# A change to a kernel

A Trainium2 kernel in raw Bass. Each change is traced through the code before it is run; then its result is given, and at the end why.

## The inputs

From the reference program:

~~~python
D_MODEL = 1024
BATCH = 1
SEQ = 512
DEPTH = 1
DEC_BATCH = 8
DEC_SEQ = 4
PAST_LEN = 4096
PAGE_SIZE = 128
MLA_HEADS = 8
QK_NOPE = 64
QK_ROPE = 32
V_HEAD = 64
Q_LORA = 256
KV_LORA = 128
FOX_HEADS = 8
FOX_HEAD_DIM = 64
FOX_W = FOX_HEADS * FOX_HEAD_DIM
MIX_WIDTH = MLA_HEADS * V_HEAD + FOX_W
IN_SIZES = (Q_LORA, KV_LORA, QK_ROPE, FOX_W, FOX_W, FOX_W, FOX_HEADS)
N_IN = sum(IN_SIZES)
IN_SPLITS = tuple(int(v) for v in np.cumsum(IN_SIZES)[:-1])
N_GROUPS = 4
EXPERTS_PER_GROUP = 8
TOP_K = 2
D_EXPERT = 256
Q_BLOCK = 128
ROPE_THETA = 10000.0
EPS = 1e-6
NEG = -1e30
MLA_SCALE = (QK_NOPE + QK_ROPE) ** -0.5
FOX_SCALE = FOX_HEAD_DIM ** -0.5
kernel_name = "hymba_mla_fox_hier_moe_step"
~~~

The reference program's inputs, by name, type and shape:

~~~text
x_prompt: float32 [1, 512, 1024]
x_sample: float32 [8, 4, 1024]
cache_mla_latent: float32 [320, 1, 128, 128]
cache_mla_krope: float32 [320, 1, 128, 32]
cache_fox_k: float32 [320, 1, 128, 8, 64]
cache_fox_v: float32 [320, 1, 128, 8, 64]
cache_fox_logf: float32 [320, 1, 128, 8]
page_table: int32 [8, 32]
c_prompt: float32 [1, 1024]
c_sample: float32 [8, 1024]
w_ada: float32 [1, 1024, 6144]
b_ada: float32 [1, 6144]
g_pre_mix: float32 [1, 1024]
g_post_mix: float32 [1, 1024]
g_pre_ffn: float32 [1, 1024]
g_post_ffn: float32 [1, 1024]
w_in: float32 [1, 1024, 1960]
b_forget: float32 [1, 8]
g_q_lora: float32 [1, 256]
g_kv_lora: float32 [1, 128]
w_uq: float32 [1, 256, 8, 96]
w_uk: float32 [1, 8, 128, 64]
w_uv: float32 [1, 8, 128, 64]
w_o: float32 [1, 1024, 1024]
w_group_router: float32 [1, 1024, 4]
b_group_router: float32 [1, 4]
w_expert_router: float32 [1, 1024, 4, 8]
b_expert_router: float32 [1, 4, 8]
w_gate: float32 [1, 4, 8, 1024, 256]
w_up: float32 [1, 4, 8, 1024, 256]
w_down: float32 [1, 4, 8, 256, 1024]
~~~

## The kernel

This version passes the check below. Parts that the changes do not touch are left out, as marked.

~~~python
from contextlib import ExitStack
import numpy as np
import concourse.bass as bass
from concourse import mybir
F32 = mybir.dt.float32
I32 = mybir.dt.int32
U32 = mybir.dt.uint32
ALU = mybir.AluOpType
ACT = mybir.ActivationFunctionType
AX = mybir.AxisListType
P = 128
D = 1024
KD = D // P
SEQ, NB, NS = 512, 8, 4
RS = NB * NS
PT = SEQ // P
NT = PT + 1
TOK = SEQ + RS
H = 8
QL, KL, R, NOPE, VH, FD = 256, 128, 32, 64, 64, 64
# ... lines 21 to 32 left out
KB = 1 - (CAP - TOK) // OB
OVER = 2 * TOK // (CAP + 1)
SLOTS = EXP * CAP + OVER * OB
EMPTY = 8192.0
EPS = 1e-6
NEG = -1e30
MLA_SCALE = (NOPE + R) ** -0.5
# ... lines 40 to 45 stand in the diff
        where[name] = (at, a.shape[1])
        at += a.shape[1]
        parts.append(a.astype(np.float32))
    return np.concatenate(parts, axis=1), where
def constants():
    p = np.arange(P)
# ... lines 52 to 55 left out
    tab["negtri"] = -1.0 * np.concatenate([p[:, None] <= p[None, :], np.ones((P, SEQ - P))], axis=1)
# ... lines 57 to 59 left out
    g, hh = p // HQ, (p % HQ) // NS
    tab["spread"] = np.concatenate(
        [(j[:, None] == CJ * c + g[None, :]) & (h[:, None] == hh[None, :]) for c in range(4)], axis=1)
    tab["mod32"] = (p[:, None] % HQ) == (p[None, :] % HQ)
    half = R // 2
    inv = np.power(np.float32(10000.0), (-np.arange(half, dtype=np.float32) / np.float32(half)))
    pos = np.zeros((P, NT), np.float32)
    pos[:, :PT] = (np.arange(SEQ).reshape(PT, P)).T
# ... lines 68 to 75 left out
    m = np.zeros((P, HQ))
# ... lines 77 to 79 left out
    m[:HQ] = np.tile(np.where(np.arange(NS)[None, :] <= (np.arange(HQ) % NS)[:, None], 0.0, NEG), (1, 2))
# ... lines 81 to 103 left out
    def bank(self, name):
        return self.at[name] % 2
# ... lines 106 to 113 left out
def layer(nc, a, o, cst, where, h2_rows, slot_rows, y_rows, cst2, where2):
    U = Units(LOOP_UNITS)
    with ExitStack() as ctx:
        ps = ctx.enter_context(nc.psum_tensor("ps", [P, 4096], F32))
        used = [0]
        def region(n):
            used[0] += n
            return ctx.enter_context(nc.sbuf_tensor(f"region{used[0]}", [P, n], F32))
# ... lines 122 to 126 left out
        def split(v, **k):
            (key, n), = k.items()
            return v.rearrange(f"p (a {key}) -> p a {key}", **k)
        s = {}
        def sem(name):
            if name not in s:
                s[name] = ctx.enter_context(nc.semaphore(name))
            return s[name]
        def bank(i, n=512):
            return ps[:, 512 * i:512 * i + n]
# ... lines 137 to 142 left out
        hT = split(sb(KD * TOK, HT0), b=TOK)
        G = sb(2 * D)
        modT = split(sb(4 * KD * 9), b=9)
# ... lines 146 to 166 left out
        bfg, brt = vec[:, QL + KL:QL + KL + H], vec[:, QL + KL + H:]
        st = sb(40)
        idx = sb(NB * (NC + 1) + 16)
        SCR = (region(52900 - used[0]), 0)
# ... lines 171 to 173 left out
        xn = [sb(D, plus(R2, 6144)), sb(D, plus(R2, 7168))]
# ... lines 175 to 216 left out
        qa_b, qr_b = lp(HQ), lp(HQ)
# ... lines 218 to 221 left out
        pnT = lp(2 * HQ)
        m2, mn, bia = lp(2), lp(2), lp(2)
        mx4 = vec[:, 0:2 * 160]
        sm, smn, rin = lp(2), lp(2), lp(2)
        Osb = lfT
        nm, psm, prc = lp(8), lp(8), lp(8)
        consts1 = lp(4)
        wo = split(sb(KD * D, SCR), b=D)
        gb = sb(D, plus(SCR, 8192))
# ... lines 231 to 236 stand in the diff
        rtmp = [sb(NT * 8, plus(rt0, 340 + 40 * i)) for i in range(8)]
        EW = plus(SCR, 15400)
        wgu = [split(sb(KD * 2 * F, at), b=2 * F) for at in (ZF0, QA0, SCR, plus(SCR, 6144))]
        wdn = [split(sb(2 * D, at), b=D) for at in (plus(ZF0, 4096), EW, plus(SCR, 4096), plus(SCR, 10240))]
        hg = [sb(D, plus(EW, 2048)), sb(D, plus(EW, 3072))]
        gu_s, act_s = sb(GW, plus(EW, 4096)), split(sb(2 * CAP, plus(EW, 4480)), b=CAP)
        actT = split(sb(2 * CAP, plus(EW, 4672)), b=CAP)
        hgT = split(sb(KD * CAP, HT0), b=CAP)
        ysb = [sb(D, plus(HT0, D)), sb(D, plus(HT0, 2 * D))]
        pair = [[sb(D, plus(SCR, D * (2 * t + j)) if t < PT else plus(ZF0, D * j)) for j in range(2)] for t in range(NT)]
        ysum = [sb(D, plus(ZF0, 4 * D)), sb(D, plus(ZF0, 5 * D))]
        qflat = qr.rearrange("p t n -> p (t n)")
        pick = [split(qflat[:, 160 * j:160 * j + 160], b=EXP) for j in range(2)]
        both, place, yplace, scr32 = [split(qflat[:, 160 * j:160 * j + 160], b=EXP) for j in range(2, 6)]
# ... lines 251 to 264 left out
        KIND_F, KIND_M = 0, 1
        block = ctx.enter_context(nc.Block())
        rows = [P] * PT + [RS]
# ... lines 268 to 272 left out
        def _(sp):
            sp.dma_start(ctab, cst).then_inc(sem("const_in"), 16)
            sp.dma_start(c9[0:1, :], a["c_prompt"]).then_inc(sem("c_in"), 16)
            sp.dma_start(c9[1:1 + NB, :], a["c_sample"]).then_inc(sem("c_in"), 16)
            w_ada = a["w_ada"][0].rearrange("(k p) n -> p k n", p=P)
            for n in range(12):
# ... lines 279 to 281 left out
                if n == 0:
                    sp.dma_start(b9[0:9, :], a["b_ada"].broadcast_to([9, 6 * D])).then_inc(sem("g_in"), 16)
                    for i, nme in enumerate(names):
                        sp.dma_start(g9[0:9, i, :], a[nme].broadcast_to([9, D])).then_inc(sem("g_in"), 16)
                    for ap, nme in ((gq, "g_q_lora"), (gkv, "g_kv_lora"), (bfg, "b_forget"), (brt[:, 0:NG], "b_group_router")):
                        sp.dma_start(ap, a[nme].broadcast_to([P, ap.shape[1]])).then_inc(sem("vec_in"), 16)
                    sp.dma_start(brt[:, NG:36], a["b_expert_router"].rearrange("l g e -> l (g e)").broadcast_to([P, 32])).then_inc(sem("vec_in"), 16)
                    sp.dma_start(x[:, 0:PT, :], a["x_prompt"][0].rearrange("(t p) n -> p t n", p=P)).then_inc(sem("rows_in"), 16)
                    sp.wait_ge(sem("x_zeroed"), 1)
# ... lines 291 to 302 left out
            sp.wait_ge(sem("modT"), 1)
# ... lines 304 to 317 left out
            for b in range(NB):
# ... lines 319 to 323 left out
            for i in range(4):
                sp.wait_ge(sem("fox_pv"), NC * (NB - 1) + 5 + i)
                sp.dma_start(wo[:, 2 * i:2 * i + 2, :], w_o[:, 2 * i:2 * i + 2, :]).then_inc(sem("wo_in"), 16)
# ... lines 327 to 330 left out
            sp.wait_ge(sem("mixT_a"), PT)
            sp.wait_ge(sem("mixT_d"), PT)
            sp.dma_start(x[:, 0:PT, :], a["x_prompt"][0].rearrange("(t p) n -> p t n", p=P)).then_inc(sem("rows_in"), 16)
            sp.wait_ge(sem("x_zeroed"), 2)
            sp.dma_start(x[0:RS, PT, :], a["x_sample"].rearrange("b s n -> (b s) n")).then_inc(sem("rows_in"), 16)
            sp.dma_start(wr[:, :, 0:NG], a["w_group_router"][0].rearrange("(k p) g -> p k g", p=P)).then_inc(sem("wr_in"), 16)
            sp.dma_start(wr[:, :, NG:36], a["w_expert_router"][0].rearrange("(k p) g e -> p k (g e)", p=P)).then_inc(sem("wr_in"), 16)
            wg = a["w_gate"].rearrange("l g e (k p) f -> (l g e) p k f", p=P)
            wu = a["w_up"].rearrange("l g e (k p) f -> (l g e) p k f", p=P)
            wd = a["w_down"].rearrange("l g e (k p) n -> (l g e) p k n", p=P)
            def load_expert(e, q, done):
                for src, dst in ((wg, wgu[q][:, :, 0:F]), (wu, wgu[q][:, :, F:2 * F]), (wd, wdn[q][:, :, :])):
                    sp.dma_start(dst, src[bass.ds(e, 1)].rearrange("e p k f -> (e p) k f")).then_inc(done, 16)
            for q in range(2):
# ... lines 345 to 352 stand in the diff
            with sp.Fori(1, EXP // 4) as i:
                for q in range(4):
                    sp.wait_ge(sem("down"), 4 * i + q - 3)
                    load_expert(4 * i + q, q, sem(f"ew_in{q}"))
            sp.wait_ge(sem("olist"), 1)
            flag = sp.value_load(olisti[0:1, OVER:OVER + 1], min_val=0, max_val=OVER)
            with sp.If(flag > 0):
                sp.wait_ge(sem("down"), EXP)
                for m in range(OVER):
# ... lines 362 to 364 left out
                    load_expert(e, 0, sem("ew_in0"))
                    for half in range(2):
                        n = 2 * m + half
                        if n:
                            sp.wait_ge(sem("y_over"), 16 * n)
                        at = EXP * CAP + OB * m + half * (OB - CAP)
# ... lines 371 to 373 left out
            for t in range(NT):
                if t >= 3:
                    sp.wait_ge(sem(f"pair_in{t % 3}"), 32)
                for j in range(2):
                    sp.dma_start(pair[t][j][0:rows[t], :], y_rows[j * TOK + t * P:j * TOK + t * P + rows[t], :]).then_inc(sem(f"pair_in{t % 3}"), 16)
            for t in range(NT):
                sp.wait_ge(sem("y_done"), t + 1)
                dst = o["y_prompt"][0, t * P:(t + 1) * P, :] if t < PT else o["y_sample"].rearrange("b s n -> (b s) n")
                sp.dma_start(dst, x[0:rows[t], t, :]).then_inc(sem("y_out"), 16)
            sp.wait_ge(sem("y_out"), 16 * NT)
        @block.gpsimd
        def _(pool):
            pool.memset(x[:, PT, :], 0.0).then_inc(sem("x_zeroed"), 1)
# ... lines 387 to 395 left out
            pool.tensor_scalar(basef, basef, float(QPP), C["quarter"], ALU.mult, ALU.add).then_inc(sem("idx"), 1)
# ... lines 397 to 400 left out
            for c in range(NC):
                pool.tensor_scalar(c_idx[:, c * NB:(c + 1) * NB], basef, float(NC), float(c), ALU.mult, ALU.add).then_inc(sem("idx"), 1)
# ... lines 403 to 405 left out
            pool.wait_ge(sem("modT"), 1)
# ... lines 407 to 418 left out
            for b in range(NB):
# ... lines 420 to 423 left out
                for n in range(2 * NC):
# ... lines 425 to 438 left out
                    gather(flat(slot[n % 4]), fk_rows if n < NC else fv_rows,
                           c_idx[:, c * NB + b:c * NB + b + 1], sem(f"slot{n % 4}"))
            pool.wait_ge(sem("mixT_d"), PT)
            pool.wait_ge(sem("mixT_a"), PT)
            pool.memset(x[:, PT, :], 0.0).then_inc(sem("x_zeroed"), 1)
            pool.wait_ge(sem("loop_done"), 3)
            for q in range(2):
                pool.memset(hg[q], 0.0).then_inc(sem("x_zeroed"), 1)
# ... lines 447 to 460 left out
            pool.tensor_scalar(tokf, tabf, float(TOK), -float(TOK), ALU.is_ge, ALU.mult).then_inc(sem("placei"), 1)
            pool.wait_ge(sem("placei"), 2)
            pool.tensor_tensor(tokf, tokf, tabf, ALU.add).then_inc(sem("placei"), 1)
# ... lines 464 to 467 left out
            pool.wait_ge(sem("x_zeroed"), 4)
            pool.wait_ge(sem("h2_out0"), 48)
            pool.wait_ge(sem("h2_out1"), 32)
# ... lines 471 to 491 left out
            with pool.If(flag > 0):
                for n in range(2 * OVER):
                    pool.wait_ge(sem("ocol_in"), 16 * (n + 1))
                    pool.tensor_scalar(otokf, ocolf, float(TOK), -float(TOK), ALU.is_ge, ALU.mult).then_inc(sem("placei"), 1)
                    pool.wait_ge(sem("placei"), 5 + 4 * n + 1)
                    pool.tensor_tensor(otokf, otokf, ocolf, ALU.add).then_inc(sem("placei"), 1)
# ... lines 498 to 508 left out
        def _(act):
            act.wait_ge(sem("c_in"), 32)
            act.activation(cs9[0:9, :], c9[0:9, :], ACT.Silu).then_inc(sem("cs"), 1)
            def norm_stats(v):
                for t in range(NT):
                    if t:
                        act.wait_ge(sem("sq"), NT * v + t)
                    act.activation(ps[:, 0:D], x[:, t, :], ACT.Square, accum_out=st[:, t:t + 1]).then_inc(sem("sq"), 1)
                act.wait_ge(sem("ms"), v + 1)
                act.activation(st[:, 0:NT], st[:, 0:NT], ACT.Sqrt).then_inc(sem("rt"), 1)
            def modulate(v):
                for t in range(PT):
                    act.wait_ge(sem("xn_used"), NT * v + t + 1)
# ... lines 522 to 527 stand in the diff
            norm_stats(0)
            act.wait_ge(sem("modT"), 1)
            modulate(0)
            for n in range(0, 20, 2):
                act.wait_ge(sem("z_ps"), n + 1)
                if n == 0:
                    act.wait_ge(sem("z_zero"), 2)
                i, t = n // NT, n % NT
                d = zdst(i, t)
                act.activation(d, bank(n % 4)[0:rows[t], 0:d.shape[1]], ACT.Copy).then_inc(sem("z_a"), 1)
            act.wait_ge(sem("z_d"), 10)
            act.wait_ge(sem("z_a"), 10)
            for t in range(NT):
                if t:
                    act.wait_ge(sem("lsq"), 2 * t)
                act.activation(bank(6, 256), zc[:, t, 0:QL], ACT.Square, accum_out=st[:, 10 + t:11 + t]).then_inc(sem("lsq"), 1)
                act.activation(bank(7, 128), zc[:, t, QL:QL + KL], ACT.Square, accum_out=st[:, 15 + t:16 + t]).then_inc(sem("lsq"), 1)
            act.wait_ge(sem("lms"), 2)
            act.activation(st[:, 10:20], st[:, 10:20], ACT.Sqrt).then_inc(sem("lrt"), 1)
            act.wait_ge(sem("forget_d"), 1)
            act.activation(tmp[1].rearrange("p a b -> p (a b)")[:, 0:NT * H], tmp[1].rearrange("p a b -> p (a b)")[:, 0:NT * H], ACT.Exp, scale=-1.0).then_inc(sem("forget_a"), 1)
# ... lines 549 to 552 left out
            for b in range(NB):
# ... lines 554 to 558 left out
                def k_copy(j):
# ... lines 560 to 563 left out
                    act.activation(kTs[:, (c % 2) * CJ + j % CJ, :], tb, ACT.Copy).then_inc(*took(("k", j)))
                def lat_copy(c):
                    tb = take(("lat", c))
                    act.wait_ge(sem("mla_scored"), b * NC + max(c - 1, 0))
                    act.activation(latTs[c % 2], tb, ACT.Copy).then_inc(*took(("lat", c)))
                def exps(k, dst):
                    act.wait_ge(sem(f"bias{k}"), b + 1)
                    act.wait_ge(sem("pv_done1"), b)
                    act.wait_ge(sem("pn_free"), b)
                    sc = MLA_SCALE if k == KIND_M else 1.0
                    act.activation(dst, ps[:, 1024 * k:1024 * k + 1024], ACT.Exp, bias=bia[:, k:k + 1], scale=sc,
                                   accum_out=sm[:, k:k + 1]).then_inc(sem(f"exp{k}"), 1)
                    act.activation(PN[0:HQ, NS * k:NS * k + NS], SN[0:HQ, k, :], ACT.Exp, bias=bia[0:HQ, k:k + 1],
                                   scale=sc, accum_out=smn[0:HQ, k:k + 1]).then_inc(sem(f"exp{k}"), 1)
                def p_exp(i):
# ... lines 579 to 582 left out
                    act.activation(Pp[i % 2][:, 0:n], bank(i % 2, n), ACT.Exp, bias=nm[:, i:i + 1],
                                   scale=MLA_SCALE if i % 2 == KIND_M else 1.0, accum_out=psm[:, i:i + 1]).then_inc(sem("p_exp"), 1)
                def pt_copy(m):
# ... lines 586 to 589 left out
                    act.activation(ptp[m % 2][:, 0:n], tb[:, 0:n], ACT.Copy).then_inc(*took(("pt", m)))
                def half_copy(name, dst, done):
                    tb = take(name)
                    act.wait_ge(sem(done), b)
                    act.activation(dst, tb, ACT.Copy).then_inc(*took(name))
                for j in range(0, NJ, 2):
                    k_copy(j)
                    if j == 8:
                        act.wait_ge(sem("p_scored"), 8 * b)
                        act.activation(qa_h, qabsT[:, bass.ds(b, 1), 0:SEQ].rearrange("p a n -> p (a n)"), ACT.Copy).then_inc(sem("p_staged"), 1)
                    if j == 12:
                        act.activation(fqk_h[:, :, 0:FD], zf[:, 0:PT, bass.ds(b * FD, FD)], ACT.Copy, scale=FOX_SCALE).then_inc(sem("p_staged"), 1)
                        act.activation(fqk_h[:, :, FD:2 * FD], zf[:, 0:PT, bass.ds(b * FD + FW, FD)], ACT.Copy).then_inc(sem("p_staged"), 1)
                    if j == 16:
                        act.activation(qr_h[:, :, :], qr[:, 0:PT, bass.ds(b * R, R)], ACT.Copy).then_inc(sem("p_staged"), 1)
# ... lines 605 to 607 left out
                act.activation(fqTa[0:FD, :], tb[0:FD, :], ACT.Copy).then_inc(sem("fq"), 1)
                act.activation(fkTa[0:FD, :], tb[FD:2 * FD, :], ACT.Copy).then_inc(*took("fqk"))
                lat_copy(4)
                tb = take("cv")
                act.activation(cv[:, :, :], split(tb[:, 0:PT * VH], b=VH), ACT.Copy).then_inc(*took("cv"))
# ... lines 613 to 626 left out
                p_exp(6)
                p_exp(7)
                pt_copy(6)
            act.wait_ge(sem("p_exp"), 8 * NB)
            act.wait_ge(sem("p_o"), 8 * NB)
            act.drain().then_inc(sem("loop_done"), 1)
# ... lines 633 to 660 stand in the diff
                    act.wait_ge(sem("a_ps"), n)
                act.activation(gu_s, bank(2, GW), ACT.Copy).then_inc(sem("gu_taken"), 1)
            def act_gate(n):
                act.wait_ge(sem("a_ps"), n + 1)
                if not (isinstance(n, int) and n == 0):
                    act.wait_ge(sem("a_taken"), n)
# ... lines 667 to 672 left out
            def y_main(dst):
                return act.activation(split(dst[0:CAP, 0:DW], b=DW // 2), split(ps[0:CAP, 2048:3072], b=512)[:, :, 0:DW // 2], ACT.Copy)
# ... lines 675 to 687 left out
            with act.If(flag > 0):
                act.wait_ge(sem("y_out1"), 16 * (EXP // 2))
                act.wait_ge(sem("y_out0"), 16 * (EXP // 2))
                for n in range(2 * OVER):
                    act.wait_ge(sem("gu"), EXP + n + 1)
                    act.activation(gu_s, bank(2, GW), ACT.Copy).then_inc(sem("gu_taken"), 1)
# ... lines 694 to 700 left out
            for t in range(NT):
                r = rows[t]
                act.wait_ge(sem("ysum"), t + 1)
                act.activation(pair[t][0][0:r, :], ysum[t % 2][0:r, :], ACT.Square, accum_out=st[0:r, 30 + t:31 + t]).then_inc(sem("row_sq"), 1)
                act.wait_ge(sem("row_ms"), NT + t + 1)
                act.activation(st[0:r, 30 + t:31 + t], st[0:r, 30 + t:31 + t], ACT.Sqrt).then_inc(sem("row_rt"), 1)
        @block.tensor
        def _(pe):
            def mm(out, l, r, start=True, stop=True):
                return pe.matmul(out, l, r, start=start, stop=stop, skip_group_check=True)
            def tr(out, in_):
                return pe.transpose(out, in_, ident[0:in_.shape[0], 0:in_.shape[0]])
# ... lines 713 to 731 left out
            def hbank(t):
                return ps[:, 2048 + (t % 2) * 1024:2048 + (t % 2) * 1024 + 1024]
            def norm_transpose(v, xb):
                for t in range(NT):
                    pe.wait_ge(sem("xn"), NT * v + t + 1)
                    if t >= 2:
                        pe.wait_ge(sem(f"hT_a{v}"), 4 * (t - 1))
                        pe.wait_ge(sem(f"hT_d{v}"), 4 * (t - 1))
                    r = rows[t]
                    for k in range(KD):
                        l = tr(hbank(t)[:, k * P:k * P + r], xb[t % 2][0:r, k * P:(k + 1) * P])
                    l.then_inc(sem("xn_used"), 1)
                pe.wait_ge(sem(f"hT_a{v}"), 4 * PT)
                pe.wait_ge(sem(f"hT_d{v}"), 4 * PT + 2)
            pe.wait_ge(sem("modT"), 1)
# ... lines 747 to 835 left out
            for b in range(NB):
# ... lines 837 to 923 left out
                def max_rows(k):
# ... lines 925 to 929 left out
                    tr(misc[0:1, 160:192], mn[0:HQ, k:k + 1]).then_inc(sem(f"mrow{k}"), 1)
# ... lines 931 to 1050 left out
                for j in range(NJ):
                    q = j % CJ
                    mm(O[HQ * q:HQ * q + HQ, P:2 * P], ptM[:, j * HQ:(j + 1) * HQ], lat[:, j, :], j < CJ, j >= NJ - CJ and q > 0)
                mm(O[0:HQ, P:2 * P], pnT[0:NS, HQ:2 * HQ], cnew[0:NS, :], False, True).then_inc(sem("pv_done1"), 1)
# ... lines 1055 to 1057 left out
                given("of", tr(tb[:, 0:P], Osb[:, 0:P]))
                tb = give("om")
                given("om", mm(tb[:, 0:HQ], Osb[:, P:2 * P], C["mod32"][:, 0:HQ]))
            pe.wait_ge(sem("p_o"), 8 * NB)
# ... lines 1062 to 1066 left out
            for t in range(PT):
                if t >= 2:
                    pe.wait_ge(sem("mixT_a"), t - 1)
                    pe.wait_ge(sem("mixT_d"), t - 1)
                for k in range(KD):
                    l = tr(bank(2 * (t % 2) + k // 4)[:, (k % 4) * P:(k % 4 + 1) * P], mixn[:, t, k * P:(k + 1) * P])
                    if k % 4 == 3:
                        l.then_inc(sem("mixT_ps"), 1)
            def gate_rows(v):
                for half in range(2):
                    mm(bank(4 + half), C["sel_prompt"][0:9, :], G[0:9, v * D + half * 512:v * D + half * 512 + 512])
                    l = mm(bank(6 + half)[0:RS, :], C["sel_sample"][0:9, :], G[0:9, v * D + half * 512:v * D + half * 512 + 512])
                l.then_inc(sem("gb_ps"), 1)
# ... lines 1080 to 1114 stand in the diff
                    w = C["negtri"][:, 0:P] if u == t else C["negtri"][:, P:2 * P]
                    l = mm(cnt_ps[:, t, :], w, both[:, u, :], u == 0, u == min(t, NT - 1))
            l.then_inc(sem("cnt_ps"), 1)
            pe.wait_ge(sem("routing"), 2)
            tr(bank(2)[:, 0:P], over).then_inc(sem("over_ps"), 1)
            pe.wait_ge(sem("routing"), 3)
# ... lines 1121 to 1125 left out
            def rows_T(q2):
                for k in range(KD):
                    l = tr(ps[:, k * P:(k + 1) * P], hg[q2][:, k * P:(k + 1) * P])
                return l
            def gate_up(q):
                for k in range(KD):
                    for g in range(SIDE):
                        mm(bank(2)[HQ * g:HQ * g + HQ, 0:GW], hgT[:, k, HQ * g:HQ * g + HQ], wgu[q][:, k, 0:GW], k == 0, k == KD - 1)
                    for g in range(SIDE):
                        l = mm(bank(2)[CAP:P, g * P:(g + 1) * P], hgT[:, k, HQ * g:HQ * g + HQ], wgu[q][:, k, GW:2 * F], k == 0 and g == 0, k == KD - 1)
                return l
            def act_T():
                for k in range(SIDE):
                    l = tr(bank(3)[:, k * P:(k + 1) * P], gu_s[:, k * P:(k + 1) * P])
                return l
            def down(q):
                def main(k, half):
                    for g in range(SIDE):
                        l = mm(bank(4 + half)[HQ * g:HQ * g + HQ, 0:DW // 2], actT[:, k, HQ * g:HQ * g + HQ],
# ... lines 1145 to 1166 left out
            def step(i, q, first=False, last=False):
                n = 4 * i + q
                pe.wait_ge(sem(f"ew_in{q}"), 48 * i + 48)
# ... lines 1170 to 1209 left out
        def _(dve):
            link = [0]
            def then(ins):
                link[0] += 1
                ins.then_inc(sem("dve_chain"), 1)
                dve.wait_ge(sem("dve_chain"), link[0])
            tt, ts, cp, stt = dve.tensor_tensor, dve.tensor_scalar, dve.tensor_copy, dve.scalar_tensor_tensor
            dve.wait_ge(sem("csT_ps"), 1)
            cp(csT[:, :, :], split(bank(4, KD * 16), b=16)[:, :, 0:9]).then_inc(sem("csT"), 1)
            dve.wait_ge(sem("g_in"), 80)
            for n in range(12):
                dve.wait_ge(sem("ring_used"), n + 1)
                tt(mod[0:9, n * 512:(n + 1) * 512], bank(6 + n % 2)[0:9, :], b9[0:9, n * 512:(n + 1) * 512], ALU.add).then_inc(sem("mod_taken"), 1)
            dve.wait_ge(sem("mod_taken"), 12)
            for v in range(2):
                m = mod[0:9, (3 * v + 1) * D:(3 * v + 2) * D]
                stt(m, m, 1.0, g9[0:9, 2 * v, :], ALU.add, ALU.mult).then_inc(sem("mod_rows"), 1)
# ... lines 1227 to 1229 left out
            cp(modT[:, :, :], split(bank(5), b=16)[:, :, 0:9]).then_inc(sem("modT"), 1)
            def hbank(t):
                return ps[:, 2048 + (t % 2) * 1024:2048 + (t % 2) * 1024 + 1024]
            def norm_modulate(v, xb):
                dve.wait_ge(sem("sq"), NT * v + NT)
                ts(st[:, 0:NT], st[:, 0:NT], 1.0 / D, EPS, ALU.mult, ALU.add).then_inc(sem("ms"), 1)
                dve.wait_ge(sem("rt"), v + 1)
                then(dve.reciprocal(st[:, 5:5 + NT], st[:, 0:NT]))
                if v == 0:
                    dve.wait_ge(sem("modT"), 1)
                for t in range(NT + 1):
                    if t < NT:
                        if t >= 2:
                            dve.wait_ge(sem("xn_used"), NT * v + t - 1)
                        ts(xb[t % 2], x[:, t, :], st[:, 5 + t:6 + t], None, ALU.mult).then_inc(sem("xn"), 1)
                    if t >= 1:
                        m = t - 1
                        dve.wait_ge(sem("xn_used"), NT * v + m + 1)
                        if m < PT:
                            for k in range(KD // 2, KD):
                                ts(hT[:, k, m * P:(m + 1) * P], hbank(m)[:, k * P:(k + 1) * P], modT[:, 16 * v + 8 + k, 0:1],
                                   modT[:, 16 * v + k, 0:1], ALU.mult, ALU.add).then_inc(sem(f"hT_d{v}"), 1)
                        else:
                            src = split(hbank(m), b=P)[:, :, 0:RS].rearrange("p k (b s) -> p k b s", s=NS)
                            dst = hT[:, :, SEQ:TOK].rearrange("p k (b s) -> p k b s", s=NS)
                            sh = modT[:, 16 * v:16 * v + 8, 1:9].unsqueeze(3).broadcast_to([P, KD, NB, NS])
                            sc = modT[:, 16 * v + 8:16 * v + 16, 1:9].unsqueeze(3).broadcast_to([P, KD, NB, NS])
                            tt(dst, src, sc, ALU.mult).then_inc(sem(f"hT_d{v}"), 1)
                            dve.wait_ge(sem(f"hT_d{v}"), 4 * PT + 1)
                            tt(dst, dst, sh, ALU.add).then_inc(sem(f"hT_d{v}"), 1)
            norm_modulate(0, xn)
            for n in range(1, 20, 2):
# ... lines 1262 to 1266 left out
                cp(d, bank(n % 4)[0:rows[t], 0:d.shape[1]]).then_inc(sem("z_d"), 1)
# ... lines 1268 to 1271 left out
            ts(st[:, 10:15], st[:, 10:15], 1.0 / QL, EPS, ALU.mult, ALU.add).then_inc(sem("lms"), 1)
# ... lines 1273 to 1362 left out
            for b in range(NB):
# ... lines 1364 to 1378 left out
                ts(diag[0:64, :, 0:4], fqTs[0:64, :, bass.ds(b * NS, NS)], FOX_SCALE, None, ALU.mult).then_inc(sem("q_staged"), 1)
                ts(diag[64:128, :, 4:8], fqTs[64:128, :, bass.ds(b * NS, NS)], FOX_SCALE, None, ALU.mult).then_inc(sem("q_staged"), 1)
                cp(split(qa_b, b=NS), qabsT[:, :, bass.ds(b * NS + SEQ, NS)]).then_inc(sem("q_staged"), 1)
# ... lines 1382 to 1385 left out
                tt(fkTa[64:64 + H, :], ncumT[64:64 + H, :], ident[64:64 + H, bass.ds(b + 64, 1)].broadcast_to([H, SEQ]), ALU.mult).then_inc(sem("fk_cum"), 1)
# ... lines 1387 to 1399 left out
                def max_all(k):
# ... lines 1401 to 1404 left out
                    cp(split(mx4[0:1, 160 * k:160 * k + P], b=HQ), mx.unsqueeze(1).broadcast_to([1, 4, HQ])).then_inc(sem(f"mx{k}"), 1)
                def bias(k):
                    dve.wait_ge(sem(f"bias_ps{k}"), b + 1)
                    cp(bia[:, k:k + 1], bank(7)[:, 352 + 2 * k:353 + 2 * k]).then_inc(sem(f"bias{k}"), 1)
                def p_largest(i):
                    qb, k = i // 2, i % 2
                    n = (qb + 1) * P
                    sc = bank(i % 2, n)
                    dve.wait_ge(sem("p_scored"), 8 * b + i + 1)
                    nxt(tt(sc[:, qb * P:n], sc[:, qb * P:n], C["causal"], ALU.add))
                    if k == KIND_F:
                        dve.tensor_reduce(nm[:, i:i + 1], sc, AX.X, ALU.max, negate=True).then_inc(sem("p_max"), 1)
                    else:
                        nxt(dve.tensor_reduce(nm[:, i:i + 1], sc, AX.X, ALU.max, negate=True))
                        ts(nm[:, i:i + 1], nm[:, i:i + 1], MLA_SCALE, None, ALU.mult).then_inc(sem("p_max"), 1)
# ... lines 1420 to 1438 left out
                cp(totrep[:, :, :], tot.unsqueeze(1).broadcast_to([P, 16, H])).then_inc(sem("tot"), 1)
# ... lines 1440 to 1451 left out
                dve.tensor_reduce(mn[0:HQ, :], SN[0:HQ, :, :], AX.X, ALU.max).then_inc(sem("mn"), 1)
# ... lines 1453 to 1456 left out
                dve.tensor_reduce(m2[:, 0:1], ps[:, 0:1024], AX.X, ALU.max).then_inc(sem("max0"), 1)
# ... lines 1458 to 1469 left out
                dve.tensor_reduce(m2[:, 1:2], ps[:, 1024:2048], AX.X, ALU.max).then_inc(sem("max1"), 1)
# ... lines 1471 to 1487 left out
                cp(pnT[0:NS, :], tb[0:NS, 0:2 * HQ]).then_inc(*took("pn"))
# ... lines 1489 to 1501 left out
                ts(Osb[:, 0:P], bank(6)[:, 0:P], rin[:, 0:1], None, ALU.mult).then_inc(sem("osb"), 1)
                ts(Osb[:, P:2 * P], bank(6)[:, P:2 * P], rin[:, 1:2], None, ALU.mult).then_inc(sem("osb"), 1)
                p_out(7)
                tb = take("of")
                for p in range(4):
                    for h2 in range(2):
                        at = HQ * p + (2 * p + h2) * NS
# ... lines 1509 to 1513 left out
                cp(olT[:, :, bass.ds(b * NS, NS)], split(tb[:, 0:HQ], b=NS)).then_inc(*took("om"))
                assert loc[0] == PER, loc[0]
            dve.wait_ge(sem("p_o"), 8 * NB)
# ... lines 1517 to 1519 left out
            cp(hT[:, 0:4, SEQ:TOK], split(bank(7)[:, 0:4 * RS], b=RS)).then_inc(sem("mixTs"), 1)
            cp(hT[:, 4:8, SEQ:TOK], mixTs[:, :, :]).then_inc(sem("mixTs"), 1)
            for t in range(PT):
                dve.wait_ge(sem("mixT_ps"), 2 * t + 2)
                cp(hT[:, 4:8, t * P:(t + 1) * P], split(bank(2 * (t % 2) + 1), b=P)).then_inc(sem("mixT_d"), 1)
            def gates(v):
                dve.wait_ge(sem("gb_ps"), v + 1)
                cp(gb, ps[:, 2048:3072]).then_inc(sem("gb"), 1)
                cp(gbs[0:RS, :], ps[0:RS, 3072:4096]).then_inc(sem("gb"), 1)
# ... lines 1529 to 1555 stand in the diff
            tt(ge, lg[:, :, 0:NG], v5.unsqueeze(2).broadcast_to([P, NT, NG]), ALU.subtract).then_inc(sem("router_d"), 1)
            dve.wait_ge(sem("router_a"), 1)
            gw = rtmp[0][:, 5:10]
            then(dve.tensor_reduce(v5, ge, AX.X, ALU.add))
            then(dve.reciprocal(gw, v5))
            then(tt(ge, ge, gw.unsqueeze(2).broadcast_to([P, NT, NG]), ALU.mult))
            then(dve.tensor_reduce(gw, ge, AX.X, ALU.max))
            def first_largest(hot, vals, top, n, scr):
                order = C["first8"][:, 0:n].unsqueeze(1).broadcast_to([P, NT, n])
                then(tt(hot, vals, top.unsqueeze(2).broadcast_to([P, NT, n]), ALU.is_equal))
                then(tt(hot, hot, order, ALU.mult))
                then(dve.tensor_reduce(scr, hot, AX.X, ALU.max))
                then(tt(hot, order, scr.unsqueeze(2).broadcast_to([P, NT, n]), ALU.is_equal))
# ... lines 1569 to 1573 left out
            l8 = lg[:, :, NG:36].rearrange("p t (g e) -> p t g e", g=NG)
            for g in range(NG):
                dst = es if g == 0 else t8
                then(tt(dst, l8[:, :, g, :], hotg[:, :, g:g + 1].broadcast_to([P, NT, NE]), ALU.mult))
                if g:
                    then(tt(es, es, t8, ALU.add))
            then(dve.tensor_reduce(v5, es, AX.X, ALU.max))
            tt(es, es, v5.unsqueeze(2).broadcast_to([P, NT, NE]), ALU.subtract).then_inc(sem("router_d"), 1)
# ... lines 1582 to 1601 left out
            tt(both[:, :, :], pick[0][:, :, :], pick[1][:, :, :], ALU.add).then_inc(sem("routing"), 1)
# ... lines 1603 to 1622 left out
            ts(osel, osel, C2["over_expert"], None, ALU.mult).then_inc(sem("routing"), 1)
# ... lines 1624 to 1628 left out
            dve.tensor_reduce(olistf[:, OVER:OVER + 1], over, AX.X, ALU.add).then_inc(sem("placed"), 1)
# ... lines 1630 to 1665 left out
            with dve.If(flag > 0):
                for n in range(2 * OVER):
# ... lines 1668 to 1670 left out
                    act_in().then_inc(sem("a_taken"), 1)
                    dve.wait_ge(sem("down"), EXP + n + 1)
                    if n:
                        dve.wait_ge(sem("y_over"), 16 * n)
                    else:
                        dve.wait_ge(sem("y_out0"), 16 * (EXP // 2))
# ... lines 1677 to 1694 stand in the diff
                tt(x[0:r, t, :], x[0:r, t, :], yt[0][0:r, :], ALU.add).then_inc(sem("y_done"), 1)
CHAIN_PER = 40
_INS = ["x_prompt", "x_sample", "cache_mla_latent", "cache_mla_krope", "cache_fox_k", "cache_fox_v", "cache_fox_logf",
        "page_table", "c_prompt", "c_sample", "w_ada", "b_ada", "g_pre_mix", "g_post_mix", "g_pre_ffn", "g_post_ffn",
        "w_in", "b_forget", "g_q_lora", "g_kv_lora", "w_uq", "w_uk", "w_uv", "w_o", "w_group_router", "b_group_router",
        "w_expert_router", "b_expert_router", "w_gate", "w_up", "w_down"]
_OUTS = [("y_prompt", (1, SEQ, D)), ("y_sample", (NB, NS, D)),
         ("p_ckv", (1, 1, SEQ, KL)), ("p_kr", (1, 1, SEQ, R)), ("p_fk", (1, 1, SEQ, H, FD)), ("p_fv", (1, 1, SEQ, H, FD)),
         ("p_lf", (1, 1, SEQ, H)),
         ("s_ckv", (NB, 1, NS, KL)), ("s_kr", (NB, 1, NS, R)), ("s_fk", (NB, 1, NS, H, FD)), ("s_fv", (NB, 1, NS, H, FD)),
         ("s_lf", (NB, 1, NS, H))]
def kernel(**inputs):
# ... lines 1707 to 1719 left out
    for i, (name, shape) in enumerate(_OUTS):
        outs[name] = nc.dram_tensor(f"out_{i}_dram", shape, _mybir.dt.float32, kind="ExternalOutput").ap()
    h2_rows = nc.dram_tensor("h2_rows", (TOK, D), _mybir.dt.float32, kind="Internal").ap()
    slot_rows = nc.dram_tensor("slot_rows", (SLOTS, 1), _mybir.dt.float32, kind="Internal").ap()
    y_rows = nc.dram_tensor("y_rows", (2 * TOK, D), _mybir.dt.float32, kind="Internal").ap()
# ... lines 1725 to 1730 left out
~~~

## The check

Each version is built for the chip and then run in the instruction-level simulator with its race detector on. The run must end, and the outputs must be finite and agree with the reference within bounds. A version can fail by a data race, a semaphore race, a deadlock, NaN or inf, wrong values, a read of memory that it has not written, or a refusal by the build. The simulator fills memory that was never written with NaN and refuses most reads of bytes that still belong to an earlier tile. The race detector takes semaphore waits and drains, with what follows from them, as order. Queue order serves between TensorE's matmuls and transposes, except in the row-tile case below; on another engine it does not order a compute instruction's write after an earlier compute instruction's read, whatever the distance. It also counts as data races, when nothing orders them, two engines on one PSUM bank and 32-partition quadrant, reads included; two matmuls from different row tiles of one tiling mode into one bank and quadrant; and two Pool instructions in which different Q7 cores both read or both write the same 16 partitions, the cores being counted from each operand's start partition. A wait on an engine's compute instruction covers its earlier compute instructions. Most reads of SBUF or PSUM bytes last written under another tensor's name are refused, padding included.

## Change 1, to the kernel above

~~~diff
--- before.py
+++ after.py
@@ -40,6 +40,8 @@
 FOX_SCALE = FD ** -0.5
 HQ = H * NS
 CIN = QL + KL + R + H
+ORDER = [PT] + list(range(PT))
+QD = D // 4
 def side_by_side(tab):
     at, where, parts = 0, {}, []
     for name, a in tab.items():
@@ -231,6 +233,7 @@
         gbs = sb(D, plus(SCR, 9216))
         yt = [sb(D, plus(SCR, 10240)), sb(D, plus(SCR, 11264))]
         xn2 = [sb(D, plus(SCR, 12288)), sb(D, plus(SCR, 13312))]
+        h2r = [xn2[0], xn2[1], yt[0], yt[1], gbs]
         wr = split(sb(KD * 36, plus(SCR, 14336)), b=36)
         rt0 = plus(SCR, 14336 + 288)
         lg = split(sb(NT * 36, rt0), b=36)
@@ -345,8 +348,7 @@
                 load_expert(q, q, sem(f"ew_in{q}"))
             for t in range(NT):
                 sp.wait_ge(sem("h2_a"), t + 1)
-                sp.wait_ge(sem("h2_d"), t + 1)
-                sp.dma_start(h2_rows[t * P:t * P + rows[t], :], xn2[t % 2][0:rows[t], :]).then_inc(sem(f"h2_out{t % 2}"), 16)
+                sp.dma_start(h2_rows[t * P:t * P + rows[t], :], h2r[t][0:rows[t], :]).then_inc(sem(f"h2_out{t % 2}"), 16)
             sp.wait_ge(sem("x1_done"), NT)
             for q in range(2, 4):
                 load_expert(q, q, sem(f"ew_in{q}"))
@@ -522,6 +524,12 @@
                     for k in range(KD // 2):
                         act.activation(hT[:, k, t * P:(t + 1) * P], hbank(t)[:, k * P:(k + 1) * P], ACT.Identity,
                                        bias=modT[:, 16 * v + k, 0:1], scale=modT[:, 16 * v + 8 + k, 0:1]).then_inc(sem(f"hT_a{v}"), 1)
+            def modulate_tile(i):
+                t = ORDER[i]
+                act.wait_ge(sem("xn_used"), NT + i + 1)
+                for k in range(KD // 2):
+                    act.activation(hT[:, k, t * P:(t + 1) * P], hbank(i)[:, k * P:(k + 1) * P], ACT.Identity,
+                                   bias=modT[:, 16 + k, 0:1], scale=modT[:, 24 + k, 0:1]).then_inc(sem("hT_a1"), 1)
             def hbank(t):
                 return ps[:, 2048 + (t % 2) * 1024:2048 + (t % 2) * 1024 + 1024]
             act.wait_ge(sem("rows_in"), 32)
@@ -633,28 +641,44 @@
             for t in range(PT):
                 act.wait_ge(sem("mixT_ps"), 2 * t + 1)
                 act.activation(hT[:, 0:4, t * P:(t + 1) * P], split(bank(2 * (t % 2)), b=P), ACT.Copy).then_inc(sem("mixT_a"), 1)
-            for t in range(NT):
+            for i, t in enumerate(ORDER):
                 r = rows[t]
-                act.wait_ge(sem("mixed"), t + 1)
-                if t:
-                    act.wait_ge(sem("x1_done"), t)
-                act.activation(yt[1][0:r, :], ps[0:r, (t % 2) * 1024:(t % 2) * 1024 + 1024], ACT.Square,
-                               accum_out=st[0:r, 20 + t:21 + t]).then_inc(sem("row_sq"), 1)
-                act.wait_ge(sem("row_ms"), t + 1)
+                act.wait_ge(sem("mixed"), i + 1)
+                if t == PT:
+                    act.wait_ge(sem("x_zeroed"), 4)
+                    for g in range(4):
+                        act.activation(hg[0][0:RS, QD * g:QD * g + QD], bank(0)[HQ * g:HQ * g + HQ, 0:QD], ACT.Copy).then_inc(sem("samp"), 1)
+                    act.wait_ge(sem("samp"), 4)
+                    src = hg[0][0:RS, :]
+                else:
+                    src = ps[:, (i % 2) * 1024:(i % 2) * 1024 + 1024]
+                    act.wait_ge(sem("sq"), NT + i)
+                act.activation(yt[1][0:r, :], src, ACT.Square, accum_out=st[0:r, 20 + t:21 + t]).then_inc(sem("row_sq"), 1)
+                act.wait_ge(sem("row_ms"), i + 1)
                 act.activation(st[0:r, 20 + t:21 + t], st[0:r, 20 + t:21 + t], ACT.Sqrt).then_inc(sem("row_rt"), 1)
-            act.wait_ge(sem("x1_done"), NT)
-            act.wait_ge(sem("mixed"), NT)
-            norm_stats(1)
-            modulate(1)
-            for t in range(NT):
+                if i >= 2:
+                    modulate_tile(i - 1)
+                act.wait_ge(sem("x1_done"), i + 1)
+                act.wait_ge(sem("row_sq"), i + 1)
+                act.activation(yt[1][0:r, :], x[0:r, t, :], ACT.Square, accum_out=st[0:r, t:t + 1]).then_inc(sem("sq"), 1)
+                act.wait_ge(sem("ms"), 2 + i)
+                act.activation(st[0:r, t:t + 1], st[0:r, t:t + 1], ACT.Sqrt).then_inc(sem("rt"), 1)
+            modulate_tile(NT - 1)
+            def h2_copy(t):
                 act.wait_ge(sem("h2_ps"), t + 1)
-                if t >= 2:
-                    act.wait_ge(sem(f"h2_out{t % 2}"), 16 * (t // 2))
-                act.activation(xn2[t % 2][0:rows[t], 0:512], hbank(t)[0:rows[t], 0:512], ACT.Copy).then_inc(sem("h2_a"), 1)
+                if t == 0:
+                    act.wait_ge(sem("xn_used"), 2 * NT)
+                    act.wait_ge(sem("sq"), 2 * NT)
+                    act.wait_ge(sem("x1_done"), NT)
+                act.activation(h2r[t][0:rows[t], :], hbank(t)[0:rows[t], :], ACT.Copy).then_inc(sem("h2_a"), 1)
+            h2_copy(0)
             act.wait_ge(sem("router_d"), 1)
             act.activation(rtmp[1][:, 0:NT * NG], rtmp[1][:, 0:NT * NG], ACT.Exp).then_inc(sem("router_a"), 1)
+            for t in range(1, 4):
+                h2_copy(t)
             act.wait_ge(sem("router_d"), 2)
             act.activation(rtmp[3], rtmp[3], ACT.Exp).then_inc(sem("router_a"), 1)
+            h2_copy(4)
             def act_step(n):
                 act.wait_ge(sem("gu"), n + 1)
                 if not (isinstance(n, int) and n == 0):
@@ -1080,35 +1104,67 @@
             pe.wait_ge(sem("mixTs"), 2)
             gate_rows(0)
             pe.wait_ge(sem("wo_in"), 64)
-            pe.wait_ge(sem("mixT_a"), PT)
-            pe.wait_ge(sem("mixT_d"), PT)
+            def project(i):
+                t = ORDER[i]
+                if i == 1:
+                    pe.wait_ge(sem("mixT_a"), PT)
+                    pe.wait_ge(sem("mixT_d"), PT)
+                if i >= 2:
+                    pe.wait_ge(sem("x1_done"), i - 1)
+                if t == PT:
+                    for k in range(KD):
+                        for g in range(4):
+                            l = mm(bank(0)[HQ * g:HQ * g + HQ, 0:QD], hT[:, k, SEQ:TOK], wo[:, k, QD * g:QD * g + QD], k == 0, k == KD - 1)
+                else:
+                    for half in range(2):
+                        for k in range(KD):
+                            l = mm(bank(2 * (i % 2) + half), hT[:, k, t * P:t * P + P], wo[:, k, half * 512:half * 512 + 512], k == 0, k == KD - 1)
+                l.then_inc(sem("mixed"), 1)
+            def transpose_in(i):
+                r = rows[ORDER[i]]
+                pe.wait_ge(sem("xn"), NT + i + 1)
+                if i >= 2:
+                    pe.wait_ge(sem("lg_d"), i - 1)
+                else:
+                    pe.wait_ge(sem("gb"), 2)
+                for k in range(KD):
+                    l = tr(hbank(i)[:, k * P:k * P + r], xn2[i % 2][0:r, k * P:(k + 1) * P])
+                l.then_inc(sem("xn_used"), 1)
+            def logits(i):
+                t = ORDER[i]
+                r = rows[t]
+                pe.wait_ge(sem("hT_a1"), 4 * i)
+                pe.wait_ge(sem("hT_d1"), 4 * i + 2)
+                for k in range(KD):
+                    l = mm(hbank(i)[0:r, 0:36], hT[:, k, t * P:t * P + r], wr[:, k, :], k == 0, k == KD - 1)
+                l.then_inc(sem("lg_ps"), 1)
+            project(0)
+            project(1)
+            transpose_in(0)
+            project(2)
+            transpose_in(1)
+            pe.wait_ge(sem("wr_in"), 32)
+            logits(0)
+            project(3)
+            transpose_in(2)
+            logits(1)
+            project(4)
+            transpose_in(3)
+            logits(2)
+            logits(3)
+            transpose_in(4)
+            logits(4)
             for t in range(NT):
                 r = rows[t]
-                if t >= 2:
-                    pe.wait_ge(sem("x1_done"), t - 1)
-                for half in range(2):
-                    for k in range(KD):
-                        l = mm(bank(2 * (t % 2) + half)[0:r, :], hT[:, k, t * P:t * P + r], wo[:, k, half * 512:half * 512 + 512], k == 0, k == KD - 1)
-                l.then_inc(sem("mixed"), 1)
-            pe.wait_ge(sem("x1_done"), NT)
-            norm_transpose(1, xn2)
-            pe.wait_ge(sem("wr_in"), 32)
-            for t in range(NT):
-                r = rows[t]
-                for k in range(KD):
-                    l = mm(bank(1)[0:r, t * 36:(t + 1) * 36], hT[:, k, t * P:t * P + r], wr[:, k, :], k == 0, k == KD - 1)
-            l.then_inc(sem("lg_ps"), 1)
-            for t in range(NT):
-                r = rows[t]
+                if t == 0:
+                    pe.wait_ge(sem("lg_d"), NT)
                 if t >= 2:
                     pe.wait_ge(sem("h2_a"), t - 1)
-                    pe.wait_ge(sem("h2_d"), t - 1)
                 for k in range(KD):
                     l = tr(hbank(t)[0:r, k * P:(k + 1) * P], hT[:, k, t * P:t * P + r])
                 l.then_inc(sem("h2_ps"), 1)
             pe.wait_ge(sem("routing"), 1)
             pe.wait_ge(sem("h2_a"), NT)
-            pe.wait_ge(sem("h2_d"), NT)
             cnt_ps = split(bank(3)[:, 0:(NT + 1) * EXP], b=EXP)
             for t in range(NT + 1):
                 for u in range(min(t + 1, NT)):
@@ -1529,27 +1585,52 @@
                 dve.wait_ge(sem("gb"), 2 * v + 2)
             gates(0)
             dve.wait_ge(sem("rows_in"), 64)
-            for t in range(NT):
+            then(dve.memset(lg[:, PT, :], 0.0))
+            def modulate_tile(i):
+                t = ORDER[i]
+                dve.wait_ge(sem("xn_used"), NT + i + 1)
+                if t < PT:
+                    for k in range(KD // 2, KD):
+                        ts(hT[:, k, t * P:(t + 1) * P], hbank(i)[:, k * P:(k + 1) * P], modT[:, 24 + k, 0:1],
+                           modT[:, 16 + k, 0:1], ALU.mult, ALU.add).then_inc(sem("hT_d1"), 1)
+                else:
+                    src = split(hbank(i), b=P)[:, :, 0:RS].rearrange("p k (b s) -> p k b s", s=NS)
+                    dst = hT[:, :, SEQ:TOK].rearrange("p k (b s) -> p k b s", s=NS)
+                    sh = modT[:, 16:24, 1:9].unsqueeze(3).broadcast_to([P, KD, NB, NS])
+                    sc = modT[:, 24:32, 1:9].unsqueeze(3).broadcast_to([P, KD, NB, NS])
+                    tt(dst, src, sc, ALU.mult).then_inc(sem("hT_d1"), 1)
+                    dve.wait_ge(sem("hT_d1"), 4 * i + 1)
+                    tt(dst, dst, sh, ALU.add).then_inc(sem("hT_d1"), 1)
+            def logits_out(i):
+                t = ORDER[i]
+                r = rows[t]
+                dve.wait_ge(sem("lg_ps"), i + 1)
+                tt(lg[0:r, t, :], hbank(i)[0:r, 0:36], brt[0:r, :], ALU.add).then_inc(sem("lg_d"), 1)
+            for i, t in enumerate(ORDER):
                 r = rows[t]
                 g = gb if t < PT else gbs
-                dve.wait_ge(sem("row_sq"), t + 1)
+                src = ps[:, (i % 2) * 1024:(i % 2) * 1024 + 1024] if t < PT else hg[0][0:RS, :]
+                dve.wait_ge(sem("row_sq"), i + 1)
                 ts(st[0:r, 20 + t:21 + t], st[0:r, 20 + t:21 + t], 1.0 / D, EPS, ALU.mult, ALU.add).then_inc(sem("row_ms"), 1)
-                dve.wait_ge(sem("row_rt"), t + 1)
+                dve.wait_ge(sem("row_rt"), i + 1)
                 then(dve.reciprocal(st[0:r, 25 + t:26 + t], st[0:r, 20 + t:21 + t]))
-                then(stt(yt[0][0:r, :], ps[0:r, (t % 2) * 1024:(t % 2) * 1024 + 1024], st[0:r, 25 + t:26 + t], g[0:r, :], ALU.mult, ALU.mult))
+                then(stt(yt[0][0:r, :], src, st[0:r, 25 + t:26 + t], g[0:r, :], ALU.mult, ALU.mult))
                 tt(x[0:r, t, :], x[0:r, t, :], yt[0][0:r, :], ALU.add).then_inc(sem("x1_done"), 1)
-            dve.wait_ge(sem("x1_done"), NT)
-            norm_modulate(1, xn2)
-            for t in range(NT):
-                dve.wait_ge(sem("h2_ps"), t + 1)
-                if t >= 2:
-                    dve.wait_ge(sem(f"h2_out{t % 2}"), 16 * (t // 2))
-                cp(xn2[t % 2][0:rows[t], 512:D], hbank(t)[0:rows[t], 512:D]).then_inc(sem("h2_d"), 1)
-            dve.wait_ge(sem("lg_ps"), 1)
-            then(dve.memset(lg[:, PT, :], 0.0))
-            then(cp(lg[:, 0:PT, :], split(bank(1)[:, 0:PT * 36], b=36)))
-            then(cp(lg[0:RS, PT, :], bank(1)[0:RS, PT * 36:NT * 36]))
-            then(tt(lg[:, :, :], lg[:, :, :], brt.unsqueeze(1).broadcast_to([P, NT, 36]), ALU.add))
+                if i >= 1:
+                    modulate_tile(i - 1)
+                if i >= 2:
+                    logits_out(i - 2)
+                dve.wait_ge(sem("sq"), NT + i + 1)
+                ts(st[0:r, t:t + 1], st[0:r, t:t + 1], 1.0 / D, EPS, ALU.mult, ALU.add).then_inc(sem("ms"), 1)
+                dve.wait_ge(sem("rt"), 2 + i)
+                then(dve.reciprocal(st[0:r, 5 + t:6 + t], st[0:r, t:t + 1]))
+                if i >= 2:
+                    dve.wait_ge(sem("xn_used"), NT + i - 1)
+                ts(xn2[i % 2][0:r, :], x[0:r, t, :], st[0:r, 5 + t:6 + t], None, ALU.mult).then_inc(sem("xn"), 1)
+            logits_out(NT - 2)
+            modulate_tile(NT - 1)
+            logits_out(NT - 1)
+            dve.wait_ge(sem("lg_d"), NT)
             v5 = rtmp[0][:, 0:NT]
             ge = split(rtmp[1][:, 0:NT * NG], b=NG)
             then(dve.tensor_reduce(v5, lg[:, :, 0:NG], AX.X, ALU.max))
@@ -1677,18 +1758,24 @@
                     y_sides(ysb[0]).then_inc(sem("y_taken"), 1)
                 dve.drain()
             gates(1)
-            for t in range(NT):
+            def combine(t):
                 r = rows[t]
-                g = gb if t < PT else gbs
                 dve.wait_ge(sem(f"pair_in{t % 3}"), 32 * (t // 3 + 1))
                 if t >= 2:
                     dve.wait_ge(sem("y_done"), t - 1)
                 then(ts(ysum[t % 2][0:r, :], pair[t][0][0:r, :], wsel[0:r, 0, t:t + 1], None, ALU.mult))
                 stt(ysum[t % 2][0:r, :], pair[t][1][0:r, :], wsel[0:r, 1, t:t + 1], ysum[t % 2][0:r, :], ALU.mult, ALU.add).then_inc(sem("ysum"), 1)
+            combine(0)
+            for t in range(NT):
+                r = rows[t]
+                g = gb if t < PT else gbs
                 dve.wait_ge(sem("row_sq"), NT + t + 1)
                 ts(st[0:r, 30 + t:31 + t], st[0:r, 30 + t:31 + t], 1.0 / D, EPS, ALU.mult, ALU.add).then_inc(sem("row_ms"), 1)
+                if t + 1 < NT:
+                    combine(t + 1)
                 dve.wait_ge(sem("row_rt"), NT + t + 1)
                 then(dve.reciprocal(st[0:r, 35 + t:36 + t], st[0:r, 30 + t:31 + t]))
+                dve.wait_ge(sem("ysum"), t + 1)
                 if t:
                     dve.wait_ge(sem("y_done"), t)
                 then(stt(yt[0][0:r, :], ysum[t % 2][0:r, :], st[0:r, 35 + t:36 + t], g[0:r, :], ALU.mult, ALU.mult))
~~~

### Trace

1. Hunks in order.
- Constants: `ORDER = [4,0,1,2,3]`, `QD = 256`.
- Buffers: `h2r = [xn2[0], xn2[1], yt[0], yt[1], gbs]`.
- SP: h2 stores read `h2r[t]`; the `h2_d` wait goes.
- ACT: new `modulate_tile` (hT, banks 4 and 6, `hT_a1`).
- ACT: post-mix loop in ORDER, sample rows through `hg[0]`, per-tile `sq`/`ms`/`rt`, then `h2_copy`.
- PE: `project`, `transpose_in`, `logits` interleaved; the `mixT_a`/`mixT_d` waits move inside `project(1)`.
- DVE: per-tile norm, modulate and `lg_d`; `norm_modulate(1, …)` goes.
- DVE tail: `combine(t + 1)` moves ahead of the `row_rt` wait.

2. Legality and first writers. `project(0)` writes `bank(0)[HQ * g:HQ * g + HQ, 0:QD]` with HQ=32: four column tiles of 32 partitions, 256 fp32 each, K=128, so a single row tile. `hg[0]` is zeroed by Pool (`x_zeroed` 3) and ACT waits for 4 before its four copies. The copies move quadrant g to partitions 0:32. Then `samp` 4 is waited before the Square. These close.

3. Semaphore counts. `sq` holds 5 after the first norm. In the loop it is NT+i+1 after trip i, and DVE waits `NT + i + 1`. `ms` holds 1, then 2+i; ACT waits `2 + i`. `rt` likewise. `row_sq`, `row_ms` and `row_rt` reach 5, so the tail's `NT + t + 1` still matches. `hT_d1`: tile 0 (samples) gives 2, then 4 each, so `4 * i + 2` is exact. `hT_a1`: nothing for tile 0, 4 each for tiles 1 to 4, so `4 * i` is exact. Closed.

4. Deadlock?
- Trip 0: `project(0)`, ACT, DVE `x1_done` 1, `xn` 6, then T0.
- Trip 1: DVE's `modulate_tile(0)` needs `xn_used` 6, which T0 gives; T0 sits behind `project(1)` only.
- Trip 2: `project(2)` needs `x1_done` 1. `modulate_tile(1)` needs T1, which needs `xn` 7 from trip 1. `logits_out(0)` needs L0, which needs `hT_d1` 2. T2 then needs `lg_d` 1 and `xn` 8.
- Trip 3: `project(3)` needs `x1_done` 2. L1 needs `hT_a1` 4, which ACT gives in trip 2, and `hT_d1` 6.
- Trip 4: `project(4)` needs `x1_done` 3, T3 needs `lg_d` 2, L2 follows.
- End: T4 needs `lg_d` 3, L4 needs `hT_a1` 16 and `hT_d1` 18, both reached.
No cycle appears in the printed lines.

5. PSUM banks 4-7. T0 and T1 wait `gb` 2, after both DVE reads of 4-7. L(i) reuses the first 36 columns of hbank(i) after both modulate halves are counted. T(i) for i>=2 waits `lg_d` i-1, which is the reader of L(i-2) in the same banks. The h2 transposes wait `lg_d` NT. Closed.

6. PSUM banks 0-3 before the first projection. Mix transposes use `bank(2 * (t % 2) + k // 4)`: t=0 banks 0,1; t=1 banks 2,3; t=2 banks 0,1 again; t=3 banks 2,3. ACT reads `bank(2 * (t % 2))` and counts `mixT_a`; t=2 is its third read, in bank 0. The largest wait in that PE loop is at t=3: `pe.wait_ge(sem("mixT_a"), t - 1)`, that is 2, and `mixT_d` 2 likewise. Thus the third ACT read of bank 0 is not covered.

7. What then stands between that loop and `project(0)`? `pe.wait_ge(sem("mixTs"), 2)`, `gate_rows(0)` and `pe.wait_ge(sem("wo_in"), 64)`. Before, `mixT_a` PT and `mixT_d` PT followed. Now these are under `if i == 1:`, so `project(0)` runs without them, with `t == PT` and its output in bank 0, columns 0:256, all four quadrants.

8. Does another wait imply `mixT_a` 3? The `mixTs` increments are DVE copies into `hT[:, …, SEQ:TOK]`, standing before DVE's own `mixT_d` loop, so they say nothing of ACT's third copy. `wo_in` comes from four DMAs gated by `fox_pv`, issued by SP before its `mixT_a` wait. `gate_rows(0)` writes banks 4-7 without any wait in its printed body. Lines 1062 to 1066 are left out, but they precede the transposes and cannot wait for copies of them. So no order holds.

9. Consequence. ACT's copy for t=2 reads all of bank 0 while PE may be overwriting columns 0:256. The Trainium skill says PSUM access is to be semaphore-guarded by bank and quadrant, and that a TensorE write against a ScalarE read there raises a collision; here even the bytes coincide. Being unordered, the pair is a data race and a bank conflict. Timing could hide the corruption, but not the lack of order.

10. h2 stores. SCR offsets in fp32: gb 8192, gbs 9216, yt 10240 and 11264, xn2 12288. `wgu[3]` is at 6144 with size 8·512=4096, thus 6144..10240, over gbs. `wdn[3]` is 10240..12288, over both yt. SP stores `h2r[2]`, `h2r[3]` and `h2r[4]`, waits `x1_done` NT only, then calls `load_expert(3, …)`. Nothing printed between waits on `h2_out0` or `h2_out1`.

11. Is SP's queue enough order for step 10? The Trainium skill states that nothing orders DMAs across the 16 engines and that the completion semaphore is the author's ordering. The store of 32 gbs rows and a 128-partition weight load split differently over the engines, so the write after that read is unordered. The old stores read only xn2, which no expert buffer of that place overlaps. This is a second data race.

12. Other reuse. `h2_copy(0)` waits `sq` 10, `x1_done` 5 and `xn_used` 10, so yt, gbs and xn2 are free before the copies. `yt[1]` is rewritten by ACT only after `sq` or `row_sq` waits. `gates(1)` rewrites gbs after the expert work; Pool's `h2_out0` 48 stands ahead of that work.

13. Tail. `combine(t + 1)` writes ysum[(t+1)%2], whose last DVE reader is covered by `y_done` t and whose ACT reader is covered by the `row_sq` wait taken earlier for that tile. DVE waits `ysum` t+1 before reading, which covers the needed write. Closed.

14. Forecast. Two unordered pairs remain, both certain as missing order on every schedule. The first met is `project(0)` writing bank 0 against ACT's t=2 copy of the mix transpose. The second is the expert-3 load over gbs and yt against the h2 stores. Counts and waits otherwise meet, so a data race is the expected first failure.

Verdict before the run: it fails with a data race (chance of passing: 4 in 100).

### Result

The version failed with a data race.

~~~text
PsumBankConflict: PSUM bank conflict (core 0): PE WRITE(ps) and the earlier Activation READ(ps) both use PSUM bank 0, partitions 0-31, and nothing orders them: the earlier instruction is Activation instruction #409 and engine PE is only synchronized with Activation instructions through #408.
Prior Instruction I-2799 : ACT Activation wait:S[mixT_ps]>=5 out=[dt.float32@region11665_set+256:[[4352, 128], [544, 4], [1, 128]]] in=[dt.float32@ps_set:[[4096, 128], [1, 512]], 0, 1, 0] func=ActivationFunctionType.Copy  update:S[mixT_a]++1
Current Instruction I-10245 :  PE Matmult wait:S[wo_in]>=64 out=[dt.float32@ps_set:[[4096, 32], [1, 256]]] in=[dt.float32@region52900_set:[[21151, 128], [1, 256]], dt.float32@region11665_set+512:[[4352, 128], [1, 32]]] start_tensor_calc=True stop_tensor_calc=False tile_size=(128, 32) tile_position=(0, 0) 
~~~

## Trying a fix

Steps 6 to 8 found it: PE Matmult I-10245 is `project(0)`, held only by `wo_in` 64; Activation I-2799 (#409, `mixT_ps` 5) is the t=2 copy and raises `mixT_a` to 3. Steps 10 and 11 name the second race, also mended: expert 3's load now waits for both h2 store counts.

~~~diff
--- before.py
+++ after.py
@@ -351,4 +351,6 @@
                 sp.dma_start(h2_rows[t * P:t * P + rows[t], :], h2r[t][0:rows[t], :]).then_inc(sem(f"h2_out{t % 2}"), 16)
             sp.wait_ge(sem("x1_done"), NT)
+            sp.wait_ge(sem("h2_out0"), 48)
+            sp.wait_ge(sem("h2_out1"), 32)
             for q in range(2, 4):
                 load_expert(q, q, sem(f"ew_in{q}"))
@@ -1107,4 +1109,6 @@
             def project(i):
                 t = ORDER[i]
+                if i == 0:
+                    pe.wait_ge(sem("mixT_a"), PT - 1)
                 if i == 1:
                     pe.wait_ge(sem("mixT_a"), PT)
~~~

`mixT_a` 3 covers the last read of bank 0, and ACT's fourth copy reads bank 2, so `project(0)` may still run beside it. Counts 48 and 32 are the totals of three and two stores, all issued before SP waits, so no cycle arises. Every buffer under expert 3 is then free. The remaining risk is a fault in left-out lines, such as a reader that relied on a removed wait, or in the reordered tiles. Chance of passing: 80 in 100.

The patched version passed the check.

The run confirms that both edits build and pass together; neither was tested alone, and the patched version was not run on a chip. The patch cures both faults but over-orders one: SP also holds expert 2's load, whose buffers end at 6144, behind the stores, which gives up that overlap. The cause's "held only by `wo_in` 64" is false: `pe.wait_ge(sem("mixTs"), 2)` also stands before `project(0)`.

## Why change 1 failed

The deciding rule is in the check's terms and on the Trainium skill's PSUM page: a TensorE write and a ScalarE read of one bank and quadrant need order. Before the change, the waits for `mixT_a` and `mixT_d` PT ahead of the whole projection loop gave it. On a chip that runs the two at the same time, `PSUM_COLLISION` can be raised and the copy can read wrong data; a write that lands before the copy feeds overwritten values to `hT`. The harm depends on timing.

The trace in hindsight. The forecast of a data race was right. Steps 6 to 8 decided it and hold. Step 6's words "the third ACT read of bank 0" are loose: ACT reads bank 0 twice in that loop, at t=0 and t=2, and the uncovered read is ACT's third in all. Step 8 names left-out lines but does not rest on them, since they precede the transposes.

The result confirms the pair of step 9. The race of steps 10 and 11 was never reported by a run, since the first fault stopped the check; it rests on the printed offsets, the missing wait and, for `gbs`, the different split of the 32-row store and the 128-partition load over the DMA engines. Step 11 gives that argument for `gbs` alone. The two `yt` stores and the load over them all cover 128 partitions, and within one ring a later packet's write comes after an earlier packet's read, so step 14's "both certain" is not shown for `yt`. The patched version closes it with `h2_out0` 48, for three stores, and `h2_out1` 32, for two.

To carry over. When tiles are reordered and a wait is moved from ahead of a loop into a later trip, list each PSUM bank and quadrant that the earlier trips now write and find the order that covers its last access, read or write, on every other engine. When DMA stores get new source buffers, check that later loads over those bytes are ordered after the stores' reads. The stores' completion counts give that order; one queue gives it only where each pair of packets on the same bytes shares a ring.
